# A change to a kernel

A Trainium2 kernel in Tile. Each change is traced through the code before it is run; then its result is given, and at the end why.

## The inputs

From the reference program:

~~~python
D_MODEL = 1024
BATCH = 1
SEQ = 256
DEPTH = 1
PLE_DIM = 256
D_POOL = 512
POOL_WINDOWS = (2, 4, 8, 16)
N_POOL_GROUPS = len(POOL_WINDOWS)
POOL_GROUP = D_POOL // N_POOL_GROUPS
D_ATTN = D_MODEL - D_POOL
N_HEADS = 8
HEAD_DIM = D_ATTN // N_HEADS
MOBA_BLOCK = 256
MOBA_TOPK = 3
Q_CHUNK = 32
NUM_BUCKETS = 32
MAX_DISTANCE = 128
D_FF = 2816
CONV_WIDTH = 3
EPS = 1e-6
D_IN = D_POOL + 3 * D_ATTN
DEPTH_2 = 2
N_MEM = 256
N_MIXERS = 3
HEAD_DIM_2 = 64
MIX_HEADS = 12
MIX_WIDTH = MIX_HEADS * HEAD_DIM_2
XA_HEADS = 4
XA_WIDTH = XA_HEADS * HEAD_DIM_2
OUT_IN = MIX_WIDTH + XA_WIDTH
ROPE_THETA = 500000.0
ROT_DIM = HEAD_DIM_2 // 4
LN_EPS = 1e-5
RMS_EPS = 1e-6
DEEPNORM_ALPHA = (2.0 * DEPTH_2) ** 0.25
DEEPNORM_BETA = (8.0 * DEPTH_2) ** -0.25
NSA_KV_HEADS = 4
NSA_GROUP = MIX_HEADS // NSA_KV_HEADS
NSA_KV_WIDTH = NSA_KV_HEADS * HEAD_DIM_2
CMP_LEN = 32
CMP_STRIDE = 16
CMP_HIDDEN = 128
SEL_BLOCK = 64
SEL_TOPK = 16
WINDOW = 512
NSA_QBLOCK = 32
MLA_Q_RANK = 256
def setup_inputs(seed=0):
    out = dict(first_inputs(seed))
    for name, value in second_inputs(seed + 1).items():
        if name != "x":
            out[name + "_2"] = value
    return out
def setup_inputs(seed=0):
    import zlib
    import numpy as np
    out = dict(_drawn_inputs(seed))
    spreads = {}
    factors = {'conv_b': 3.584,
     'nsa_cmp_pe_2': 6.227,
     'mla_q_norm_2': 8.0,
     'mla_kv_norm_2': 8.0,
     'moe_b_grp_2': 6.314,
     'moe_b_exp_2': 8.0}
    for name, (base, spread) in spreads.items():
        noise = np.random.default_rng([zlib.crc32(name.encode()), seed]).standard_normal(out[name].shape)
        drawn = base * np.exp(spread * noise) if base else spread * noise
        out[name] = __import__('jax').numpy.asarray(drawn.astype(out[name].dtype))
    for name, factor in factors.items():
        out[name] = (out[name] * factor).astype(out[name].dtype)
    return out
~~~

## The kernel

This version passes the check below. Parts that the changes do not touch are left out, as marked.

~~~python
import math
from contextlib import ExitStack
import numpy as np
import concourse.bass as bass
import concourse.tile as tile
from concourse import mybir
from concourse.bass import ds
F32 = mybir.dt.float32
F32R = mybir.dt.float32r
BF = mybir.dt.bfloat16
I32 = mybir.dt.int32
AF = mybir.ActivationFunctionType
OP = mybir.AluOpType
AX = mybir.AxisListType
S = 256
# ... lines 16 to 20 left out
def _columns(parts):
    at, c = {}, 0
    for name, a in parts:
        at[name] = (c, c + a.shape[1])
        c += a.shape[1]
    return at, np.ascontiguousarray(np.concatenate([a for _, a in parts], 1).astype(np.float32))
# ... lines 27 to 31 left out
def _constants():
    p = np.arange(128)
    causal = np.where(p[None, :] <= p[:, None], 0.0, NEG)
    before = (p[:, None] < p[None, :]).astype(np.float32)
# ... lines 36 to 63 left out
    slots = np.broadcast_to(np.arange(CAP, dtype=np.float32)[None, :], (128, CAP))
    at, blob = _columns([
        ("ident", np.eye(128)), ("causal", causal), ("before", before), ("perm", perm), ("inv_n", inv_n),
        ("sgn_n", sgn_n), ("rot_n", rot_n), ("inv_m", inv_m), ("sgn_m", sgn_m), ("cmp01", cmp01.reshape(128, 32)),
        ("cmpneg", cmpneg.reshape(128, 32)), ("head6", head6), ("tie", tie), ("fix", fix), ("slots", slots)])
    d = 255 - np.arange(384)
    buckets = np.zeros((33, 384), np.float32)
    buckets[_rel_bucket(d), np.arange(384)] = (d >= 0)
    buckets[32] = np.where(d >= 0, 0.0, NEG)
    return at, blob, buckets
# ... lines 74 to 76 left out
def _layout(i):
# ... lines 78 to 80 left out
    for l in range(2):
        rb[:20, l] = np.concatenate([f("moe_b_grp_2")[l], f("moe_b_exp_2")[l]])
        w = np.concatenate([f("moe_w_grp_2")[l], f("moe_w_exp_2")[l]], 1)
        rw.append(w.reshape(8, 128, 20).transpose(1, 0, 2).reshape(128, 160))
    pe = f("nsa_cmp_pe_2")[0].reshape(2, 16, 128).transpose(2, 0, 1).reshape(128, 32)
    at, vecs = _columns([
        ("g_mix_pre", _cols(f("g_mix_pre"), 8)), ("g_ffn_pre", _cols(f("g_ffn_pre"), 8)),
        ("pool_scale", _cols(f("pool_scale"), 4)), ("conv_w", _cols(f("conv_w"), 66)), ("conv_b", _cols(f("conv_b"), 22)),
        ("ln_g", _cols(f("ln_g_2"), 32)), ("ln_b", _cols(f("ln_b_2"), 32)), ("q_norm", _cols(f("mla_q_norm_2"), 2)),
        ("kv_norm", _cols(f("mla_kv_norm_2"), 1)), ("rb", rb), ("pe", pe), ("rw", np.concatenate(rw, 1)),
        ("w2", f("nsa_cmp_w2_2")[0].transpose(1, 0, 2).reshape(128, 128))])
    a = {
        "cblob": CBLOB, "buckets": BUCKETS, "vecs": vecs,
        "x": f("x")[0], "xT": f("x")[0].T, "pT": f("p")[0, 0].T, "memT": f("mem_2")[0].T,
        "positions": f("positions_2").astype(np.int32), "rel_bias": f("rel_bias"),
        "rows": np.concatenate([f("g_mix_post"), f("g_ffn_post"), f("ln_g_2").reshape(4, D), f("ln_b_2").reshape(4, D)], 0),
        "w_in": f("w_in")[0], "w_pool": f("w_pool")[0], "w_out": f("w_out")[0], "w_up": f("w_up")[0],
        "w_down": f("w_down")[0], "w_ple": f("w_ple")[0], "w_ple_gate": f("w_ple_gate")[0],
        "nsa_w_in": f("nsa_w_in_2")[0], "cmp_w1": f("nsa_cmp_w1_2")[0], "mla_w_in": f("mla_w_in_2")[0],
        "mla_w_uq": f("mla_w_uq_2")[0], "mla_w_ukv": f("mla_w_ukv_2")[0], "mem_w_kv": f("mem_w_kv_2"),
        "w_out2": f("w_out_2"), "moe_w_gate": f("moe_w_gate_2"), "moe_w_up": f("moe_w_up_2"),
        "moe_w_down": f("moe_w_down_2"),
    }
    return {k: np.ascontiguousarray(v) for k, v in a.items()}, at
ROW = {"g_mix_post": 0, "g_ffn_post": 1}
class K:
    def __init__(self, es, tc, A, vat, dbg):
        self.es, self.tc, self.nc, self.A, self.vat, self.dbg = es, tc, tc.nc, A, vat, dbg
        self.ring = es.enter_context(tc.tile_pool(name="ring", bufs=RING))
# ... lines 110 to 118 stand in the diff
            self.nc.sync.dma_start(self.dbg[name], ap)
    def ps(self, tag=None):
        if tag is None:
            self.nps += 1
            tag = "acc" if self.both and self.nps % 2 else "mm"
        return self.PS.tile([128, 512], F32, name="ps_" + tag, tag=tag)
    def load(self, src, shape):
        t = self.ring.tile(shape, F32, name="ring", tag="ring")
        self.nc.sync.dma_start(t, src)
        return t
    def chunk(self, w, r0, nr, c0, ncol):
        return self.load(w[r0:r0 + nr, c0:c0 + ncol].rearrange("(k p) f -> p k f", p=128), [128, nr // 128, ncol])
    def c(self, name):
        a, b = CAT[name]
        return self.cst[:, a:b]
    def v(self, name, i=None, n=1):
        a, b = self.vat[name]
        return self.vecs[:, a:b] if i is None else self.vecs[:, a + i:a + i + n]
    def split(self, src, view=None, n=1024):
        nc = self.nc
        hi = self.ws.tile([128, n], F32R, name="whi", tag="whi")
        lo = self.ws.tile([128, n], F32R, name="wlo", tag="wlo")
        h, l = (hi, lo) if view is None else (view(hi), view(lo))
        nc.scalar.copy(h, src)
        nc.vector.tensor_sub(l, src, h)
        return h, l
    def mm3(self, out, lhs, rhs, start, stop):
        mm = self.nc.tensor.matmul
        mm(out, lhs[0], rhs[0], start=start, stop=False)
        mm(out, lhs[0], rhs[1], start=False, stop=False)
        mm(out, lhs[1], rhs[0], start=False, stop=stop)
    def rsqrt(self, v, n):
        nc = self.nc
        i = self.small.tile([128, n], I32, name="rs_i")
        t = self.small.tile([128, n], F32, name="rs_t")
        r = self.small.tile([128, n], F32, name="rs_r")
# ... lines 155 to 157 left out
        for _ in range(3):
# ... lines 159 to 167 left out
    def rms_r(self, ss, n, dim, eps):
        m = self.small.tile([128, n], F32, name="ms")
# ... lines 170 to 181 left out
    def row_bcast(self, pool, row, name):
        t = pool.tile([128, D], F32, name=name)
        r = self.A["rows"][row:row + 1, :]
        self.nc.gpsimd.dma_start(t, bass.AP(tensor=r.tensor, offset=r.offset, ap=[[0, 128], [1, D]]))
        return t
    def setup(self):
        nc, A, keep = self.nc, self.A, self.keep
        self.cst = keep.tile([128, CBLOB.shape[1]], F32, name="cst")
        self.vecs = keep.tile([128, A["vecs"].shape[1]], F32, name="vecs")
        nc.gpsimd.dma_start(self.vecs, A["vecs"])
        nc.gpsimd.dma_start(self.cst, A["cblob"])
        self.ident = self.c("ident")
        self.ones = keep.tile([128, 128], F32, name="ones")
        nc.vector.memset(self.ones, 1.0)
        self.identb = keep.tile([128, 128], BF, name="identb")
        nc.vector.tensor_copy(self.identb, self.ident)
        self.causalb = keep.tile([128, 128], BF, name="causalb")
        nc.vector.tensor_copy(self.causalb, self.c("causal"))
        self.act = self.es.enter_context(self.tc.tile_pool(name="act", bufs=1))
        self.xres = self.es.enter_context(self.tc.tile_pool(name="xres", bufs=1))
    def act_tile(self):
        t = self.act.tile([128, 2, 8, S], F32R, name="actT", tag="actT")
# ... lines 204 to 210 stand in the diff
            nc.vector.scalar_tensor_tensor(P[:, :, :nk], sc, scale, bias, op0=OP.mult, op1=OP.add)
            nc.vector.tensor_reduce(nm, P[:, :, :nk], axis=AX.X, op=OP.max, negate=True)
            src, s = P[:, :, :nk], 1.0
        else:
            nc.vector.tensor_reduce(nm, sc, axis=AX.X, op=OP.max, negate=True)
            nc.vector.tensor_scalar(nm, nm, scale, None, op0=OP.mult)
            src, s = sc, scale
        for i in range(2):
            nc.scalar.activation(P[:, i, :nk], src[:, i], AF.Exp, bias=nm[:, i:i + 1], scale=s,
                                 accum_out=sm[:, i:i + 1])
        nc.vector.reciprocal(sm, sm)
        if coef is not None:
            nc.vector.tensor_mul(sm, sm, coef)
        for i in range(2):
            nc.vector.tensor_scalar(P[:, i, :nk], P[:, i, :nk], sm[:, i:i + 1], None, op0=OP.mult)
        return P
    def prob_t(self, P, nkt, PT, slot):
        nc = self.nc
        p = self.ps()
        for i in range(2):
            for kt in range(nkt):
                c = (i * nkt + kt) * 128
                nc.tensor.transpose(p[:, c:c + 128], P[:, i, kt * 128:(kt + 1) * 128], self.ident)
# ... lines 234 to 237 left out
            nc.scalar.copy(PT[:, :, slot(0):slot(0) + 2], pv)
        else:
            nc.scalar.copy(PT[:, :, slot(0)], pv[:, :, 0])
            nc.vector.tensor_copy(PT[:, :, slot(1)], pv[:, :, 1])
    def mixT_out(self, p, j, dst):
        self.nc.scalar.copy(dst[0][:, j], p[:, :S])
        self.nc.vector.tensor_sub(dst[1][:, j], p[:, :S], dst[0][:, j])
    def block1(self):
        nc, A, tc = self.nc, self.A, self.tc
        es = ExitStack()
        self.ws = es.enter_context(tc.tile_pool(name="ws", bufs=2))
        x = self.xres.tile([128, 2, D], F32, name="x", tag="x")
        mx = ExitStack()
        pm = mx.enter_context(tc.tile_pool(name="mixer", bufs=1))
        pt = mx.enter_context(tc.tile_pool(name="mixtmp", bufs=2))
        self.aw = pt
# ... lines 254 to 266 stand in the diff
        nc.vector.tensor_scalar(R, pr[:, :S], 1.0 / D, 1e-6, op0=OP.mult, op1=OP.add)
        nc.scalar.activation(R, R, AF.Sqrt)
        nc.vector.reciprocal(R, R)
        pr2 = self.ps()
        for t in range(2):
            nc.tensor.transpose(pr2[:, t * 128:(t + 1) * 128], R[:, t * 128:(t + 1) * 128], self.ident)
            nc.vector.tensor_copy(r_tok[:, t:t + 1], pr2[:, t * 128:t * 128 + 1])
        def proj(c0, evac):
            for c in range(2):
                w = self.chunk(A["w_in"], 0, D, c0 + 256 * c, 256)
                for j in range(2):
                    wv = self.split(w[:, :, j * 128:(j + 1) * 128], lambda a: a.rearrange("p (k f) -> p k f", k=8))
                    p = self.ps()
                    for k in range(8):
# ... lines 281 to 290 stand in the diff
                r = slice(64 * s, 64 * s + 64)
                nc.vector.tensor_mul(kz[r, 2 * j + s], p[r], R[r])
        proj(1024, k_evac)
        pv = [self.ps() for _ in range(2)]
        for c in range(2):
            w = self.chunk(A["w_in"], 512 * c, 512, 1536, 512)
            for kk in range(2):
                wv = self.split(w[:, 2 * kk:2 * kk + 2], lambda a: a.rearrange("p (k f) -> p k f", k=2))
                for j in range(2):
                    k = 4 * c + 2 * kk + j
                    for t in range(2):
                        ts_ = slice(t * 128, t * 128 + 128)
# ... lines 303 to 326 stand in the diff
                nk = 128 * (qt + 1)
                s = self.ps()
                sv = s.rearrange("p (i k) -> p i k", i=2)[:, :, :nk]
# ... lines 330 to 338 stand in the diff
            w_ = 2 << g
            cur, width = u[:, g], 1
            while width < w_:
                nxt = pt.tile([128, S], F32, name="win", tag="win")
                nc.vector.tensor_copy(nxt[:, :width], cur[:, :width])
                nc.vector.tensor_add(nxt[:, width:], cur[:, width:], cur[:, :S - width])
                cur, width = nxt, 2 * width
            f = CAT["fix"][0] + 15 * g
            nc.vector.tensor_mul(cur[:, :w_ - 1], cur[:, :w_ - 1], self.cst[:, f:f + w_ - 1])
            pl = pt.tile([128, S], F32, name="pl", tag="pl")
            nc.vector.scalar_tensor_tensor(pl, cur, 1.0 / w_, u[:, g], op0=OP.mult, op1=OP.subtract)
            pp = self.ps()
            nc.tensor.matmul(pp[:, :S], wp[:, g], pl, start=True, stop=True)
            sc = self.v("pool_scale", g)
            nc.scalar.activation(mixT[0][:, g], pp[:, :S], AF.Copy, scale=sc)
            nc.vector.scalar_tensor_tensor(mixT[1][:, g], pp[:, :S], sc, mixT[0][:, g], op0=OP.mult, op1=OP.subtract)
        self.show("mixT", mixT[0].bitcast(F32))
        nc.gpsimd.dma_start(x, A["x"].rearrange("(t p) d -> p t d", p=128))
        gpost = self.row_bcast(pm, 0, "gpost")
        Y = self.out_proj(A["w_out"], mixT)
        self.rms_residual(pt, x, Y, gpost)
        self.show("x1", x)
        mx.close()
        fx = ExitStack()
        pf = fx.enter_context(tc.tile_pool(name="ffn", bufs=1))
        pg = fx.enter_context(tc.tile_pool(name="ffntmp", bufs=2))
        xn = pf.tile([128, 2, D], F32, name="xn")
        for t in range(2):
            ss = self.small.tile([128, 1], F32, name="ss")
            nc.scalar.activation(xn[:, t], x[:, t], AF.Square, accum_out=ss)
            r = self.rms_r(ss, 1, D, 1e-6)
            nc.vector.tensor_scalar(xn[:, t], x[:, t], r, None, op0=OP.mult)
        h = self.act_tile()
        def evac(k, p):
            g = self.v("g_ffn_pre", k)
            nc.scalar.activation(h[0][:, k], p, AF.Copy, scale=g)
            nc.vector.scalar_tensor_tensor(h[1][:, k], p, g, h[0][:, k], op0=OP.mult, op1=OP.subtract)
        self.transposed(xn, evac)
        gpost = self.row_bcast(pf, 1, "gpost")
        self.both = False
        Y = [[self.ps("acc") for _ in range(2)] for _ in range(2)]
        for c in range(11):
            wg = self.chunk(A["w_up"], 0, D, 256 * c, 256)
            wu = self.chunk(A["w_up"], 0, D, 2816 + 256 * c, 256)
            ah = pg.tile([128, 2, S], F32R, name="ah")
            al = pg.tile([128, 2, S], F32R, name="al")
            for j in range(2):
                ft = 2 * c + j
                pgv = []
                for w in (wg, wu):
                    wv = self.split(w[:, :, j * 128:(j + 1) * 128], lambda a: a.rearrange("p (k f) -> p k f", k=8))
                    p = self.ps()
                    for k in range(8):
                        self.mm3(p[:, :S], (wv[0][:, k], wv[1][:, k]), (h[0][:, k], h[1][:, k]), k == 0, k == 7)
                    pgv.append(p)
                pgt, pvl = pgv
                cv = pg.tile([128, S], F32, name="cv")
                nc.scalar.activation(cv, pgt[:, :S], AF.Identity, scale=self.v("conv_w", 44 + ft), bias=self.v("conv_b", ft))
                nc.vector.scalar_tensor_tensor(cv[:, 1:], pgt[:, :S - 1], self.v("conv_w", 22 + ft), cv[:, 1:], op0=OP.mult, op1=OP.add)
                nc.vector.scalar_tensor_tensor(cv[:, 2:], pgt[:, :S - 2], self.v("conv_w", ft), cv[:, 2:], op0=OP.mult, op1=OP.add)
                ge = pg.tile([128, S], F32, name="ge")
                nc.scalar.activation(ge, cv, AF.Gelu_apprx_tanh)
                nc.vector.tensor_mul(ge, ge, pvl[:, :S])
                nc.scalar.copy(ah[:, j], ge)
                nc.vector.tensor_sub(al[:, j], ge, ah[:, j])
            wd = self.chunk(A["w_down"], 256 * c, 256, 0, D)
            for j in range(2):
                wv = self.split(wd[:, j])
                for t in range(2):
                    ts_ = slice(t * 128, t * 128 + 128)
                    for n in range(2):
                        ns = slice(n * 512, n * 512 + 512)
                        self.mm3(Y[t][n], (ah[:, j, ts_], al[:, j, ts_]), (wv[0][:, ns], wv[1][:, ns]),
                                 c + j == 0, c == 10 and j == 1)
        self.both = True
# ... lines 414 to 419 stand in the diff
        nc.gpsimd.dma_start(pTr, A["pT"].rearrange("(k p) t -> p k t", p=128))
        ph = pe.tile([128, 2, S], F32R, name="ph")
        pl = pe.tile([128, 2, S], F32R, name="pl")
        nc.scalar.copy(ph, pTr)
        nc.vector.tensor_sub(pl, pTr, ph)
        pw = pe.tile([128, 2, D], F32, name="pw")
        wple = self.chunk(A["w_ple"], 0, 256, 0, D)
        PW = [[self.ps() for _ in range(2)] for _ in range(2)]
        for k in range(2):
            wv = self.split(wple[:, k])
            for t in range(2):
                ts_ = slice(t * 128, t * 128 + 128)
                for n in range(2):
                    ns = slice(n * 512, n * 512 + 512)
                    self.mm3(PW[t][n], (ph[:, k, ts_], pl[:, k, ts_]), (wv[0][:, ns], wv[1][:, ns]), k == 0, k == 1)
# ... lines 435 to 437 left out
        h = self.act_tile()
# ... lines 439 to 443 left out
        for t in range(2):
            for n in range(2):
                ns = slice(n * 512, n * 512 + 512)
                sg = pe.tile([128, 512], F32, name="sg", bufs=2)
                nc.scalar.activation(sg, Z[t][n], AF.Sigmoid)
                nc.vector.tensor_mul(sg, sg, pw[:, t, ns])
                nc.vector.tensor_add(x[:, t, ns], x[:, t, ns], sg)
        self.show("x3", x)
        ex.close()
        es.close()
        return x
    def pv(self, o, PT, vs):
        mm = self.nc.tensor.matmul
        for s in range(2):
            mm(o[64 * s:64 * s + 64, :S], vs[s][:, 0], PT[:, s, 0:2], start=True, stop=False)
        for s in range(2):
            mm(o[64 * s:64 * s + 64, 128:S], vs[s][:, 1], PT[:, s, 2], start=False, stop=True)
    def out_proj(self, w, hT):
        Y = [[self.ps("acc") for _ in range(2)] for _ in range(2)]
        for n in range(2):
            for c in range(2):
                wc = self.chunk(w, 512 * c, 512, 512 * n, 512)
                for kk in range(2):
                    wv = self.split(wc[:, 2 * kk:2 * kk + 2], lambda a: a.rearrange("p (k f) -> p k f", k=2))
                    for j in range(2):
                        k = 4 * c + 2 * kk + j
                        for t in range(2):
                            ts_ = slice(t * 128, t * 128 + 128)
                            self.mm3(Y[t][n], (hT[0][:, k, ts_], hT[1][:, k, ts_]), (wv[0][:, j], wv[1][:, j]), k == 0, k == 7)
        return Y
    def rms_residual(self, pool, x, Y, g):
        nc = self.nc
        for t in range(2):
            sq = pool.tile([128, 512], F32, name="rr_sq", tag="rr")
            ss = self.small.tile([128, 2], F32, name="ss2")
            for n in range(2):
                nc.scalar.activation(sq, Y[t][n], AF.Square, accum_out=ss[:, n:n + 1])
            s1 = self.small.tile([128, 1], F32, name="ss1")
            nc.vector.tensor_add(s1, ss[:, 0:1], ss[:, 1:2])
            r = self.rms_r(s1, 1, D, 1e-6)
            for n in range(2):
                ns = slice(n * 512, n * 512 + 512)
                tmp = pool.tile([128, 512], F32, name="rr_t", tag="rr")
                nc.vector.scalar_tensor_tensor(tmp, Y[t][n], r, g[:, ns], op0=OP.mult, op1=OP.mult)
                nc.vector.tensor_add(x[:, t, ns], x[:, t, ns], tmp)
    def rope_tables(self):
        nc, A, keep = self.nc, self.A, self.keep
# ... lines 491 to 494 left out
        with self.tc.tile_pool(name="rope", bufs=1) as pr:
            pi = pr.tile([128, S], I32, name="pi")
            p = A["positions"]
            nc.gpsimd.dma_start(pi, bass.AP(tensor=p.tensor, offset=p.offset, ap=[[0, 128], [1, S]]))
# ... lines 499 to 502 left out
            def sincos(inv):
# ... lines 504 to 524 left out
                nc.scalar.activation(cs, b, AF.Sin, scale=-1.0, bias=half_pi)
# ... lines 526 to 547 left out
    def tproj256(self, w, c0, h, dst):
        nc = self.nc
        wc = self.chunk(w, 0, D, c0, 256)
        ps = [self.ps() for _ in range(2)]
# ... lines 552 to 560 left out
    def mem_kv(self, l, pool):
        nc, A = self.nc, self.A
# ... lines 563 to 565 left out
        with self.tc.tile_pool(name=f"mem{l}", bufs=1) as pm:
            mh = pm.tile([128, 8, S], F32R, name="mh")
            ml = pm.tile([128, 8, S], F32R, name="ml")
# ... lines 569 to 579 left out
    def cross(self, xq, mixT):
        nc = self.nc
        mkz, mv = self.mem
        for j in range(2):
            PT = self.aw.tile([128, 2, 2, S], F32, name="PTx", tag="PT", bufs=self.ptb)
            for qt in range(2):
# ... lines 586 to 588 left out
                P = self.softmax_pair(sv, 256, scale=0.125)
                p = self.ps()
                for i in range(2):
                    for kt in range(2):
                        cc = (i * 2 + kt) * 128
                        nc.tensor.transpose(p[:, cc:cc + 128], P[:, i, kt * 128:(kt + 1) * 128], self.ident)
# ... lines 595 to 602 left out
            self.mixT_out(o, 6 + j, mixT)
    def nsa(self, x):
        nc, A, tc = self.nc, self.A, self.tc
        es = ExitStack()
        self.ws = es.enter_context(tc.tile_pool(name="ws_n", bufs=2))
        self.mem_kv(0, es.enter_context(tc.tile_pool(name="mkv_n", bufs=1)))
        pn = es.enter_context(tc.tile_pool(name="nsa", bufs=1))
        pt = es.enter_context(tc.tile_pool(name="nsat", bufs=2))
        self.aw = pt
        h = self.act_tile()
# ... lines 613 to 617 left out
        def rope(p, outs, C, Sg, n):
# ... lines 619 to 625 left out
            for dst, r in outs:
# ... lines 627 to 665 left out
        for i, c0 in ((0, 768), (1, 1024)):
            kc = pn.tile([128, 2, S], F32, name="kc", tag="kc", bufs=2)
            self.fproj(W, c0, 256, h, lambda j, p, kc=kc: nc.scalar.copy(kc[:, j], p))
            kp = pn.tile([128, 4, 128], F32, name="kp", tag="kp", bufs=2)
# ... lines 670 to 673 left out
            bt = pn.tile([128, 16, 64], F32, name="blk", tag="blk", bufs=2)
# ... lines 675 to 679 left out
            blk.append(bt)
# ... lines 681 to 708 left out
        for c in range(2):
            hv = pn.tile([128, 6, 16], F32, name="hv", tag="hv", bufs=2)
# ... lines 711 to 721 left out
        for qt in range(2):
# ... lines 723 to 730 left out
            mx = self.small.tile([128, 12], F32, name="cmx")
            sm = self.small.tile([128, 12], F32, name="csm")
            nc.vector.tensor_add(sc, p[:, :192].rearrange("p (h n) -> p h n", h=12), neg)
            nc.vector.tensor_reduce(mx, sc, axis=AX.X, op=OP.max)
            nc.vector.tensor_sub(sc, sc, mx.unsqueeze(2).to_broadcast([128, 12, 16]))
            nc.scalar.activation(sc, sc, AF.Exp, scale=0.125)
            nc.vector.tensor_mul(sc, sc, m01)
            nc.vector.tensor_reduce(sm, sc, axis=AX.X, op=OP.add)
            nc.vector.tensor_scalar(sm, sm, 1e-30, None, op0=OP.max)
            nc.vector.reciprocal(sm, sm)
            nc.vector.tensor_mul(sm, sm, gates[:, qt, :, 0])
            nc.vector.tensor_mul(sc, sc, sm.unsqueeze(2).to_broadcast([128, 12, 16]))
            p = self.ps()
            scf = sc.rearrange("p h n -> p (h n)")
            for c in range(2):
                nc.tensor.transpose(p[:96, c * 128:(c + 1) * 128], scf[:, c * 96:(c + 1) * 96], self.ident)
            nc.scalar.copy(PcT[:, :, qt * 128:(qt + 1) * 128], p[:96, :256].rearrange("p (c q) -> p c q", c=2))
        mixT = self.act_tile()
        for j in range(6):
            o = self.ps("acc")
            PTs = []
            for s in range(2):
                hd = 2 * j + s
                c, r = divmod(hd, 6)
                kv = hd // 3
                qi = q[:, 3 * c + r % 3]
                PT = pt.tile([128, 2, 3, 128], F32, name="PT", tag="PT", bufs=self.ptb)
                PTs.append(PT)
                for qt in range(2):
                    nk = 128 * (qt + 1)
                    sp = self.ps("mm")
                    sv = sp.rearrange("p (i k) -> p i k", i=2)[:, :, :nk]
                    nc.tensor.matmul(sv, qi[:, qt * 128:qt * 128 + 128], kall[:, kv, :, :nk], start=True, stop=False)
                    for i in range(2):
                        nc.tensor.matmul(sv[:, i, nk - 128:], self.identb, self.causalb, start=False, stop=(i == 1))
                    P = self.softmax_pair(sv, nk, coef=gates[:, qt, hd, 1:3], scale=0.125)
                    self.prob_t(P, qt + 1, PT, (lambda kt: 0) if qt == 0 else (lambda kt: 1 + kt))
            mm = nc.tensor.matmul
            for s in range(2):
                hd = 2 * j + s
                c, r = divmod(hd, 6)
                mm(o[64 * s:64 * s + 64, :S], vb[:96, c, r], PcT[:, c], start=True, stop=False)
            for i in range(2):
                for s in range(2):
                    kv = (2 * j + s) // 3
                    mm(o[64 * s:64 * s + 64, :S], vs[:, i, 0, kv * 64:kv * 64 + 64], PTs[s][:, i, 0:2], start=False, stop=False)
                for s in range(2):
                    kv = (2 * j + s) // 3
                    mm(o[64 * s:64 * s + 64, 128:S], vs[:, i, 1, kv * 64:kv * 64 + 64], PTs[s][:, i, 2], start=False, stop=(i == 1))
            self.mixT_out(o, j, mixT)
        self.cross(xq, mixT)
        self.show("mix0", mixT[0].bitcast(F32))
        self.residual_ln(pt, x, self.out_proj(A["w_out2"][0], mixT))
        es.close()
    def mla(self, x):
        nc, A, tc = self.nc, self.A, self.tc
        es = ExitStack()
        self.ws = es.enter_context(tc.tile_pool(name="ws_m", bufs=2))
        self.mem_kv(1, es.enter_context(tc.tile_pool(name="mkv_m", bufs=1)))
        pn = es.enter_context(tc.tile_pool(name="mla", bufs=1))
        pt = es.enter_context(tc.tile_pool(name="mlat", bufs=2))
        self.aw = pt
        h = self.act_tile()
# ... lines 794 to 808 left out
        sq = pn.tile([128, 3, S], F32, name="sqm")
        def lat(i, p, gain):
            nc.scalar.activation(sq[:, i], p, AF.Square)
# ... lines 812 to 844 left out
        R = []
        for tiles, dim in (((0, 1), 256), ((2,), 128)):
            p = self.ps()
            for i in tiles:
                nc.tensor.matmul(p[:, :S], self.ones, sq[:, i], start=(i == tiles[0]), stop=(i == tiles[-1]))
# ... lines 850 to 853 left out
            R.append(r)
        r_kv = pn.tile([128, 2], F32, name="r_kv")
        p = self.ps()
        for t in range(2):
            nc.tensor.transpose(p[:, t * 128:(t + 1) * 128], R[1][:, t * 128:(t + 1) * 128], self.ident)
            nc.vector.tensor_copy(r_kv[:, t:t + 1], p[:, t * 128:t * 128 + 1])
        TR = pn.tile([128, S], F32, name="TR")
        nc.vector.tensor_mul(TR, self.Tq, R[0])
        wu = self.load(A["mla_w_ukv"], [128, 1536]).rearrange("p (h a f) -> p a h f", h=12, a=2)
        v = pn.tile([128, 2, 12, 64], F32, name="v")
        for a in range(2):
            for hb in range(2):
                wv = self.split(wu[:, a, 6 * hb:6 * hb + 6], lambda z: z.rearrange("p (h f) -> p h f", h=6), n=384)
                if a == 0:
                    for i in range(3):
# ... lines 869 to 873 left out
                        nc.vector.tensor_mul(kall[:64, hd:hd + 2], p[:64].rearrange("p (s q) -> p s q", s=2),
                                             R[1][:64].unsqueeze(1).to_broadcast([64, 2, S]))
# ... lines 876 to 897 left out
        mixT = self.act_tile()
        scale = 1.0 / math.sqrt(96.0)
        for j in range(6):
            PT = pt.tile([128, 2, 3, 128], F32, name="PT", tag="PT", bufs=self.ptb)
            for qt in range(2):
                nk = 128 * (qt + 1)
                sp = self.ps()
                sv = sp.rearrange("p (i k) -> p i k", i=2)[:, :, :nk]
# ... lines 906 to 908 left out
                P = self.softmax_pair(sv, nk, scale=scale)
                self.prob_t(P, qt + 1, PT, (lambda kt: 0) if qt == 0 else (lambda kt: 1 + kt))
            o = self.ps()
            self.pv(o, PT, [v[:, :, 2 * j + s] for s in range(2)])
            self.mixT_out(o, j, mixT)
        self.cross(xq, mixT)
        self.show("mix1", mixT[0].bitcast(F32))
        self.residual_ln(pt, x, self.out_proj(A["w_out2"][1], mixT))
        es.close()
    def residual_ln(self, pool, x, Y):
        nc = self.nc
        for t in range(2):
            st = self.small.tile([128, 2, 6], F32, name="ln_st")
            mv = self.small.tile([128, 2], F32, name="ln_mv")
            for n in range(2):
                ns = slice(n * 512, n * 512 + 512)
                nc.vector.scalar_tensor_tensor(x[:, t, ns], x[:, t, ns], ALPHA, Y[t][n], op0=OP.mult, op1=OP.add)
                nc.vector.bn_stats(st[:, n], x[:, t, ns])
            nc.vector.bn_aggr(mv, st)
            ve = self.small.tile([128, 1], F32, name="ln_ve")
# ... lines 929 to 931 left out
    def moe(self, l, x):
        nc, A, tc = self.nc, self.A, self.tc
        es = ExitStack()
        pn = es.enter_context(tc.tile_pool(name=f"moe{l}", bufs=1))
        pt = es.enter_context(tc.tile_pool(name=f"moet{l}", bufs=2))
# ... lines 937 to 939 left out
        xT = pn.tile([128, 8, S], F32, name="xT")
        self.transposed(x, lambda k, p: nc.scalar.activation(xT[:, k], p, AF.Identity, scale=lng(k), bias=lnb(k)))
        rw = self.v("rw")[:, 160 * l:160 * l + 160].rearrange("p (k n) -> p k n", k=8)
        p = self.ps()
        for k in range(8):
            nc.tensor.matmul(p[:20, :S], rw[:, k], xT[:, k], start=(k == 0), stop=(k == 7))
        lT = pn.tile([20, S], F32, name="lT")
        nc.scalar.activation(lT, p[:20, :S], AF.Identity, bias=self.v("rb")[:20, l:l + 1], scale=1.0)
# ... lines 948 to 992 left out
        nc.gpsimd.tensor_copy(befb, self.c("before"))
# ... lines 994 to 1008 left out
        nc.vector.tensor_mul(w, ex[:, 2:10].rearrange("p (t g) e -> p t (g e)", t=2), self_)
        s2 = pn.tile([128, 2, 2], F32, name="s2")
        nc.vector.tensor_reduce(s2[:, 0], w, axis=AX.X, op=OP.add)
        nc.vector.tensor_reduce(s2[:, 1], ex[:, 0:2], axis=AX.X, op=OP.add)
        nc.vector.tensor_mul(s2[:, 0], s2[:, 0], s2[:, 1])
        nc.vector.reciprocal(s2[:, 0], s2[:, 0])
        gate = pn.tile([128, 2, 16], F32, name="gate")
        nc.vector.tensor_mul(gate, w, s2[:, 0].unsqueeze(2).to_broadcast([128, 2, 16]))
        ghl = pn.tile([128, 2, 16, 2], F32R, name="ghl")
        nc.scalar.copy(ghl[:, :, :, 0], gate)
        nc.vector.tensor_sub(ghl[:, :, :, 1], gate, ghl[:, :, :, 0])
        self.show(f"gate{l}", gate)
        slots = self.c("slots").unsqueeze(1).to_broadcast([128, 2, CAP])
        def places(pr):
            Sp = pt.tile([128, 2, 128], F32R, name="Sp", bufs=3)
            for t in range(2):
                nc.vector.tensor_tensor(Sp[:, t].rearrange("p (e c) -> p e c", e=2), slots,
                                        pos[:, t, 2 * pr:2 * pr + 2].unsqueeze(2).to_broadcast([128, 2, CAP]), op=OP.is_equal)
            return Sp
        self.both = False
        F = [[self.ps("acc") for _ in range(2)] for _ in range(2)]
        for pr in range(8):
            Sp = places(pr)
            xg = pt.tile([128, 8, 128], F32, name="xg")
            for d4 in range(2):
                p = self.ps()
                for dd in range(4):
                    dsl = slice((4 * d4 + dd) * 128, (4 * d4 + dd) * 128 + 128)
                    o = p[:, dd * 128:dd * 128 + 128]
                    for t in range(2):
                        nc.tensor.matmul(o, xh[:, t, dsl], Sp[:, t], start=(t == 0), stop=False)
                        nc.tensor.matmul(o, xl[:, t, dsl], Sp[:, t], start=False, stop=(t == 1))
                for dd in range(4):
                    k = 4 * d4 + dd
                    nc.scalar.activation(xg[:, k], p[:, dd * 128:dd * 128 + 128], AF.Identity, scale=lng(k), bias=lnb(k))
            p = self.ps()
            for t in range(2):
                nc.tensor.matmul(p[:, 256:260], Sp[:, t], ghl[:, t, 2 * pr:2 * pr + 2].rearrange("p e h -> p (e h)"),
                                 start=(t == 0), stop=(t == 1))
            for t in range(2):
# ... lines 1049 to 1051 left out
            gw = self.small.tile([128, 1], F32, name="gw")
# ... lines 1053 to 1056 left out
            for w_ in ("moe_w_gate", "moe_w_up"):
# ... lines 1058 to 1066 left out
                gu.append(p)
# ... lines 1068 to 1079 left out
            yp = [self.ps() for _ in range(2)]
# ... lines 1081 to 1083 left out
                        nc.tensor.matmul(yp[n][64 * e:64 * e + 64], hT[:, k, 64 * e:64 * e + 64],
                                         wd[k // 2, e][:, k % 2, n * 512:n * 512 + 512], start=(k == 0), stop=(k == 3))
            yh = pt.tile([128, 2, 512], F32R, name="yh", bufs=1)
            yl = pt.tile([128, 2, 512], F32R, name="yl", bufs=1)
            for n in range(2):
                nc.scalar.copy(yh[:, n], yp[n])
                nc.vector.tensor_sub(yl[:, n], yp[n], yh[:, n])
            for t in range(2):
                for n in range(2):
                    st = ST[:, t * 128:t * 128 + 128]
                    nc.tensor.matmul(F[t][n], st, yh[:, n], start=(pr == 0), stop=False)
                    nc.tensor.matmul(F[t][n], st, yl[:, n], start=False, stop=(pr == 7))
            if pr == 0:
                g, b = self.row_bcast(pn, 2 + 2 * l, "lg"), self.row_bcast(pn, 6 + 2 * l, "lb")
                for t in range(2):
                    nc.gpsimd.tensor_mul(x[:, t], x[:, t], g)
                    nc.gpsimd.tensor_add(x[:, t], x[:, t], b)
            if pr == 1:
                self.overflow(l, pn, pt, x, xT, gate, pos, over)
        self.both = True
        self.residual_ln(pt, x, F)
        es.close()
    def overflow(self, l, pn, pt, x, xT, gate, pos, over):
        nc, A, tc = self.nc, self.A, self.tc
        og = pn.tile([128, 16, 2], F32, name="og")
        nc.vector.scalar_tensor_tensor(og.rearrange("p e t -> p t e"), pos, CAP - 0.5, gate, op0=OP.is_gt, op1=OP.mult)
        rv = nc.values_load(over[0:1, 0:1], min_val=0, max_val=1)
        with tc.If(rv > 0):
            with tc.For_i(0, 16) as e:
                oge = pn.tile([128, 2], F32, name="oge")
                nc.vector.tensor_copy(oge, og[:, ds(e, 1)].rearrange("p e t -> p (e t)"))
                hd = pt.tile([128, 8, 128], F32, name="xg")
                hdv = hd.rearrange("p k c -> p (k c)").rearrange("p (t f) -> p t f", t=2)
# ... lines 1117 to 1123 stand in the diff
                        nc.sync.dma_start(wt, A[w][l].rearrange("e d f -> (e d) f")[ds(e * D + k * 128, 128), :])
                        for t in range(2):
                            nc.tensor.matmul(ps[w, t], xT[:, k, t * 128:t * 128 + 128], wt, start=(k == 0), stop=(k == 7))
                for t in range(2):
                    nc.scalar.activation(hdv[:, t], ps["moe_w_gate", t], AF.Silu)
# ... lines 1129 to 1139 stand in the diff
                        nc.sync.dma_start(wt, A["moe_w_down"][l].rearrange("e f d -> (e f) d")[ds(e * 512 + k * 128, 128), n * 512:n * 512 + 512])
                        for t in range(2):
                            nc.tensor.matmul(ps[t][n], hT[:, 4 * t + k], wt, start=(k == 0), stop=(k == 3))
                for t in range(2):
                    for n in range(2):
                        ns = slice(n * 512, n * 512 + 512)
                        nc.vector.scalar_tensor_tensor(x[:, t, ns], ps[t][n], 1.0 / ALPHA, x[:, t, ns], op0=OP.mult, op1=OP.add)
    def finish(self, x, out):
        nc = self.nc
        with self.tc.tile_pool(name="fin", bufs=1) as pn:
            g, b = self.row_bcast(pn, 2 + 3, "lg"), self.row_bcast(pn, 6 + 3, "lb")
            for t in range(2):
                nc.vector.tensor_mul(x[:, t], x[:, t], g)
                nc.vector.tensor_add(x[:, t], x[:, t], b)
                nc.sync.dma_start(out[t * 128:t * 128 + 128], x[:, t])
def body(tc, A, out, vat, dbg=None, stage=9):
    def stop(x):
        tc.nc.sync.dma_start(out.rearrange("(t p) d -> p t d", p=128), x)
# ... lines 1158 to 1164 stand in the diff
        k.nsa(x)
        if stage == 2:
            return stop(x)
        k.moe(0, x)
        if stage == 3:
            return stop(x)
        k.mla(x)
        if stage == 4:
            return stop(x)
        k.moe(1, x)
        k.finish(x, out)
def kernel(**inputs):
    import concourse.bacc as _bacc
    from concourse.bass_utils import run_bass_kernel_spmd as _run
    nc = _bacc.Bacc("TRN2", target_bir_lowering=False, num_devices=1)
    lay, vat = _layout(inputs)
    arrays = {f"in_{k}_dram": v for k, v in lay.items()}
    A = {k: nc.dram_tensor(f"in_{k}_dram", v.shape, mybir.dt.from_np(v.dtype), kind="ExternalInput").ap()
# ... lines 1183 to 1188 left out
~~~

## The check

Each version is built for the chip and then run in the instruction-level simulator with its race detector on. The run must end, and the outputs must be finite and agree with the reference within bounds. A version can fail by a data race, a semaphore race, a deadlock, NaN or inf, wrong values, a read of memory that it has not written, or a refusal by the build. The simulator fills memory that was never written with NaN and refuses most reads of bytes that still belong to an earlier tile. Tile gives a tile its slot at its first write; tiles of one tag take their slots in the order in which the code first writes them, while other ready work may be reordered; a deadlock over slots is found when the kernel is built.

## Change 1, to the kernel above

~~~diff
--- before.py
+++ after.py
@@ -110,9 +110,9 @@
         self.keep = es.enter_context(tc.tile_pool(name="keep", bufs=1))
         self.PS = es.enter_context(tc.tile_pool(name="ps", bufs=4, space=bass.MemoryType.PSUM))
         self.dram = es.enter_context(tc.tile_pool(name="dram", bufs=1, space=bass.MemoryType.DRAM))
-        self.small = es.enter_context(tc.tile_pool(name="small", bufs=3))
+        self.small = es.enter_context(tc.tile_pool(name="small", bufs=8))
+        self.ptb = 2
         self.nps = 0
-        self.ptb = 2
         self.both = True
     def show(self, name, ap):
         if name in self.dbg:
@@ -204,7 +204,7 @@
         return t[:, 0], t[:, 1]
     def softmax_pair(self, sc, nk, coef=None, bias=None, scale=1.0):
         nc = self.nc
-        P = self.aw.tile([128, 2, 256], F32, name="prob", tag="prob")
+        P = self.aw.tile([128, 2, 256], F32, name="prob", tag="prob", bufs=4)
         nm = self.small.tile([128, 2], F32, name="nm")
         sm = self.small.tile([128, 2], F32, name="sm")
         if bias is not None:
@@ -254,13 +254,28 @@
         xT = pm.tile([128, 8, S], F32, name="xT", tag="xT")
         nc.sync.dma_start(xT, A["xT"].rearrange("(k p) t -> p k t", p=128))
         h = self.act_tile()
-        sq = pm.tile([128, 8, S], F32, name="sq", tag="bias")
+        relb = pm.tile([33, 8], F32, name="relb")
+        nc.vector.memset(relb, 1.0)
+        nc.gpsimd.dma_start(relb[:32], A["rel_bias"])
+        bk = pm.tile([33, 384], F32, name="bk")
+        nc.gpsimd.dma_start(bk, A["buckets"])
+        pb = self.ps()
+        nc.tensor.matmul(pb[:8, :384], relb, bk, start=True, stop=True)
+        tab = pm.tile([8, 384], F32, name="tab")
+        nc.vector.tensor_copy(tab, pb[:8, :384])
+        scr = self.dram.tile([8, 384], F32, name="scr")
+        nc.gpsimd.dma_start(scr, tab)
+        skew = self.dram.tile([128, 8, 384], F32, name="skew")
+        nc.gpsimd.dma_start(skew, bass.AP(tensor=scr.tensor, offset=scr.offset, ap=[[0, 128], [384, 8], [1, 384]]))
+        bias = pm.tile([128, 8, S], F32, name="bias")
+        nc.gpsimd.dma_start(bias, bass.AP(tensor=skew.tensor, offset=skew.offset + 127, ap=[[8 * 384 - 1, 128], [384, 8], [1, S]]))
+        sq = pm.tile([128, 8, S], F32, name="sq", tag="kz")
         pr = self.ps()
         for k in range(8):
             g = self.v("g_mix_pre", k)
             nc.scalar.activation(h[0][:, k], xT[:, k], AF.Copy, scale=g)
             nc.vector.scalar_tensor_tensor(h[1][:, k], xT[:, k], g, h[0][:, k], op0=OP.mult, op1=OP.subtract)
-            nc.gpsimd.tensor_mul(sq[:, k], xT[:, k], xT[:, k])
+            nc.vector.tensor_mul(sq[:, k], xT[:, k], xT[:, k])
             nc.tensor.matmul(pr[:, :S], self.ones, sq[:, k], start=(k == 0), stop=(k == 7))
         R = pm.tile([128, S], F32, name="R")
         r_tok = pm.tile([128, 2], F32, name="r_tok")
@@ -281,10 +296,9 @@
                         self.mm3(p[:, :S], (wv[0][:, k], wv[1][:, k]), (h[0][:, k], h[1][:, k]), k == 0, k == 7)
                     evac(2 * c + j, p[:, :S])
         q = pm.tile([128, 4, S], F32, name="q")
-        kz = pm.tile([128, 8, S], F32, name="kz")
+        kz = pm.tile([128, 8, S], F32, name="kz", tag="kz")
         nc.gpsimd.memset(kz, 0.0)
         v = pm.tile([128, 2, 512], F32, name="v")
-        u = pm.tile([128, 4, S], F32, name="u")
         proj(512, lambda j, p: nc.vector.tensor_mul(q[:, j], p, R))
         def k_evac(j, p):
             for s in range(2):
@@ -303,24 +317,8 @@
                         self.mm3(pv[t], (h[0][:, k, ts_], h[1][:, k, ts_]), (wv[0][:, j], wv[1][:, j]), k == 0, k == 7)
         for t in range(2):
             nc.scalar.activation(v[:, t], pv[t], AF.Copy, scale=r_tok[:, t:t + 1])
-        proj(0, lambda j, p: nc.vector.tensor_mul(u[:, j], p, R))
-        self.show("u", u)
-        relb = pm.tile([33, 8], F32, name="relb")
-        nc.vector.memset(relb, 1.0)
-        nc.gpsimd.dma_start(relb[:32], A["rel_bias"])
-        bk = pm.tile([33, 384], F32, name="bk")
-        nc.gpsimd.dma_start(bk, A["buckets"])
-        pb = self.ps()
-        nc.tensor.matmul(pb[:8, :384], relb, bk, start=True, stop=True)
-        tab = pm.tile([8, 384], F32, name="tab")
-        nc.vector.tensor_copy(tab, pb[:8, :384])
-        scr = self.dram.tile([8, 384], F32, name="scr")
-        nc.sync.dma_start(scr, tab)
-        skew = self.dram.tile([128, 8, 384], F32, name="skew")
-        nc.sync.dma_start(skew, bass.AP(tensor=scr.tensor, offset=scr.offset, ap=[[0, 128], [384, 8], [1, 384]]))
-        bias = pm.tile([128, 8, S], F32, name="bias", tag="bias")
-        nc.sync.dma_start(bias, bass.AP(tensor=skew.tensor, offset=skew.offset + 127, ap=[[8 * 384 - 1, 128], [384, 8], [1, S]]))
-        mixT = self.act_tile()
+        outs = []
+        self.both = False
         for j in range(4):
             PT = pt.tile([128, 2, 3, 128], F32, name="PT", tag="PT", bufs=self.ptb)
             for qt in range(2):
@@ -330,9 +328,16 @@
                 nc.tensor.matmul(sv, q[:, j, qt * 128:qt * 128 + 128], kz[:, 2 * j:2 * j + 2, :nk], start=True, stop=True)
                 P = self.softmax_pair(sv, nk, bias=bias[:, 2 * j:2 * j + 2, (128 - 128 * qt):], scale=0.125)
                 self.prob_t(P, qt + 1, PT, (lambda kt: 0) if qt == 0 else (lambda kt: 1 + kt))
-            o = self.ps()
+            o = self.ps("acc")
             self.pv(o, PT, [v[:, :, (2 * j + s) * 64:(2 * j + s) * 64 + 64] for s in range(2)])
-            self.mixT_out(o, 4 + j, mixT)
+            outs.append(o)
+        u = pm.tile([128, 4, S], F32, name="u")
+        proj(0, lambda j, p: nc.vector.tensor_mul(u[:, j], p, R))
+        self.show("u", u)
+        mixT = self.act_tile()
+        for j in range(4):
+            self.mixT_out(outs[j], 4 + j, mixT)
+        self.both = True
         wp = pm.tile([128, 4, 128], F32, name="wp")
         nc.gpsimd.dma_start(wp, A["w_pool"].rearrange("g c d -> c g d"))
         for g in range(4):
@@ -414,6 +419,7 @@
         self.rms_residual(pg, x, Y, gpost)
         self.show("x2", x)
         fx.close()
+        self.rope_tables()
         ex = ExitStack()
         pe = ex.enter_context(tc.tile_pool(name="ple", bufs=1))
         pTr = pe.tile([128, 2, S], F32, name="pTr")
@@ -1117,7 +1123,7 @@
                 ps = {}
                 for w in ("moe_w_gate", "moe_w_up"):
                     for t in range(2):
-                        ps[w, t] = self.ps("mm")
+                        ps[w, t] = self.ps()
                 for w in ("moe_w_gate", "moe_w_up"):
                     for k in range(8):
                         wt = pt.tile([128, 512], F32, name="hd")
@@ -1129,11 +1135,11 @@
                     nc.vector.scalar_tensor_tensor(hdv[:, t], hdv[:, t], oge[:, t:t + 1], ps["moe_w_up", t], op0=OP.mult, op1=OP.mult)
                 hT = pt.tile([128, 8, 128], F32, name="xg")
                 for t in range(2):
-                    p = self.ps("mm")
+                    p = self.ps()
                     for k in range(4):
                         nc.tensor.transpose(p[:, k * 128:k * 128 + 128], hdv[:, t, k * 128:k * 128 + 128], self.ident)
                     nc.vector.tensor_copy(hT[:, 4 * t:4 * t + 4], p.rearrange("p (k c) -> p k c", k=4))
-                ps = [[self.ps("mm") for _ in range(2)] for _ in range(2)]
+                ps = [[self.ps() for _ in range(2)] for _ in range(2)]
                 for k in range(4):
                     for n in range(2):
                         wt = pt.tile([128, 512], F32, name="hd")
@@ -1158,7 +1164,6 @@
     with ExitStack() as es:
         k = K(es, tc, A, vat, dbg or {})
         k.setup()
-        k.rope_tables()
         x = k.block1()
         if stage == 1:
             return stop(x)
~~~

### Trace

1. The hunks in order.
 - `small` goes from `bufs=3` to 8. `self.ptb = 2` only moves by a line.
 - Tag `prob` gets `bufs=4` at 2 KiB per slot.
 - The bias-table chain (`relb`, `bk`, `pb`, `tab`, `scr`, `skew`, `bias`) moves ahead of the norm, and its three later DMAs move from `nc.sync` to `nc.gpsimd`. `sq` leaves tag `bias` for tag `kz`, and its multiply moves from gpsimd to vector.
 - `kz` takes tag `kz`.
 - The `u` projection moves behind attention. `both` becomes False there, and four `o` tiles stay in tag `acc`. `mixT` is allocated later.
 - `rope_tables()` moves from `body` into `block1`, after `fx.close()`.
 - `overflow` uses `self.ps()` in place of `self.ps("mm")`.

2. Early bias chain: is every byte written before it is read?
 - `memset(relb, 1.0)` writes 33 rows, then the DMA overwrites rows 0..31, so row 32 stays 1.0. The matmul contracts 33 rows and writes `pb[:8, :384]`, 1536 bytes, inside one 2 KiB bank.
 - `tensor_copy(tab, pb[:8, :384])` reads exactly those columns.
 - `skew` row p, head h, column c sits at 3072p + 384h + c. The bias read sits at 127 + 3071p + 384h + k. At p=0, k=0 this is column 127. At p=127, k=0 it is column 0 of row 127. At p=0, k=255 it is column 382, below 384. Every index stays inside its row and head.

3. The same chain on the GpSimd queue: the Trainium skill's DMA page says two DMAs on one queue are not ordered, so `scr` to `skew` to `bias` needs completion waits.
 - The tiles `scr` and `skew` come from the `dram` pool. The hand-built patterns carry `tensor=scr.tensor` and `tensor=skew.tensor`, so each read names the tensor that the previous DMA wrote, and Tile generates the wait. Queue order is not what orders them.
 - Legality: all three are plain float32 copies with a contiguous last dimension. The SBUF destination `bias` steps partitions only in dim 0. `skew` and `bias` are at most about 1024 runs each, or 64 per engine if spread over 16. That page puts the descriptor rings in an SBUF carveout, and the counts are modest against it.

4. Can the gpsimd queue stall in a cycle? The `scr` DMA waits for `tab`, which waits for `pb`, which waits for `relb` and `bk`. Those come from earlier gpsimd DMAs and a vector memset. The next gpsimd compute, `memset(kz, 0.0)`, is not an input of that chain. No cycle.

5. Tag `kz`, one slot of 8 KiB: `sq` is written first, at `tensor_mul(sq[:, k], ...)`. `kz` is first written by the memset.
 - The last reader of `sq` is the ones matmul at k=7, which needs only `xT` and `self.ones`. It runs with nothing of `kz` pending, so the slot frees and the memset waits for it.
 - `bias` is now alone in its slot, so its early DMA does not collide with `sq`. Two 8 KiB slots exist before and after, so this hunk does not grow the pool.
 - The vector multiply of two SBUF inputs reads the same tile `xT`, hence the same start quadrant.

6. PSUM during attention: 4 `mm` plus 4 `acc` slots make 8 banks.
 - Before attention, `pv` holds one slot of each tag. The two activations into `v` read them, and both are released.
 - j=0: with `both` False, `s` and the `prob_t` tile use `mm`, and `o` takes the first `acc` slot. j=1 and j=2 take the next two, and j=3 takes the last. All four `acc` slots are then held.
 - Does anything ask for a fifth `acc` before a release? `proj(0)` calls `self.ps()` with `both` False, giving `mm`. Its tiles are read one at a time into `u`. `mixT_out(outs[j], ...)` then reads all four outs before `self.both = True`. The first `acc` request from the pooling loop, and the four of `out_proj`, come after in code. This closes.
 - Each `o` has its own bank, and `pv` is unchanged: starts for both halves, then the accumulating parts.

7. Tag `actT`, one slot shared by `h` and `mixT`: the last reads of `h` are now the matmuls of `proj(0)`. `mixT` is first written by `scalar.copy(dst[0][:, j], ...)` in `mixT_out`, after that projection. Had `mixT_out` stayed in the attention loop, it would have waited on readers coded later. The outs held in PSUM are what avoids this. `proj(0)` needs no `actT` or `acc` slot, so the wait is finite.
 - Columns: attention writes `mixT` 4..7 and pooling writes 0..3, so all eight are present for `out_proj`.
 - `R` and `u` have their own slots in `pm`, which closes only at `mx.close()`.

8. Parity of `nps`: four untagged calls vanish in attention, an even number. `ps("acc")` does not count. The overflow adds 4 + 2 + 4 = 10, also even. A moved `pb` only shifts which tags serve the short-lived tiles between its new and old places. The mm/acc mix of later phases stays the same on entry, so the `PW` block allocates as before.

9. Overflow: `moe` sets `self.both = False` before the `pr` loop, and `overflow` is called at `pr == 1`, before `self.both = True`. So `self.ps()` returns `mm`, the same tag as before. `F` keeps the four `acc` slots undisturbed.

10. `rope_tables` in its new place: does it need anything gone, or does an earlier reader exist?
 - It ran before `self.ws` and `self.aw` existed, so it depends on neither. It draws from `keep` and a short `rope` pool, opened after `fx` closes and closed before `ex` opens, so nesting holds.
 - The late `keep` tiles are not new in kind. `setup` opened `act` and `xres` before the old call too, and `small` gains names as late as `gw`.
 - `self.Tq` is read in `mla`. The printed part of `block1` reads no rope table, and `nsa` starts after `block1` returns. The body's middle lines are left out.

11. `prob` with `bufs=4`: `softmax_pair` is its only allocator, so the count is consistent. The cost is 4 KiB in each attention phase.

12. `small` with `bufs=8`: the printed widths are 1 to 12 floats per tag, so five extra copies of each come to a few KiB in all. The widths passed to `rsqrt` and `rms_r` in left-out lines, `RING`, and much of the `nsa` and `mla` pools are not printed, so the total cannot be formed. For the mixer, the printed tiles give roughly 46 KiB in `pm` and 22 KiB in `pt`, with 16 each for `ws` and `actT` and 8 for `x`. That leaves ample room for a ring of several 8 KiB slots under the 208 KiB the Trainium skill's SBUF page gives.
 - More slots only relax waits. Each small tile is still written before it is read.

13. Weighing: no ordering, slot or index fault was found. The riskiest new access is the set of four `acc` tiles held across `proj(0)`, closed by `self.both = False` with the `mixT_out` loop standing before `self.both = True`. What remains is space in phases whose tiles are not printed, where `small` and `prob` grow. The forecast is a pass, with a build refusal for space as the main alternative.

Verdict before the run: it passes the check (chance of passing: 80 in 100).

### Result

The version passed the check.

## Why change 1 passed

A near version deadlocked:

~~~text
DeadlockException: Deadlock detected!
Tile Sp_6476 (needed by I-6477, InstTensorTensor from kernel.py::1022) is waiting for a slot of tag 'Sp' (without tag= or offset=, a tile's tag is its name) of pool 'moet0' (bufs=3); all of that tag's slots are held by Sp_6008, Sp_6164, Sp_6320.
Tile ps_5883 (needed by I-5867, BassTileConditionalBlock from kernel.py::1106) is waiting for a slot of tag 'ps' (without tag= or offset=, a tile's tag is its name) of pool 'ps' (bufs=8); only 4 of that tag's slots are held (by ps_5527, ps_5528, ps_5529, ps_5530), but this control-flow block can't start until as many are free as its body uses.
[cut]
~~~

From that version to this one (the hunks that bear on the fault; 8 others are left out):

~~~diff
--- before.py
+++ after.py
@@ -109,13 +109,18 @@
         self.ring = es.enter_context(tc.tile_pool(name="ring", bufs=RING))
         self.keep = es.enter_context(tc.tile_pool(name="keep", bufs=1))
-        self.PS = es.enter_context(tc.tile_pool(name="ps", bufs=8, space=bass.MemoryType.PSUM))
+        self.PS = es.enter_context(tc.tile_pool(name="ps", bufs=4, space=bass.MemoryType.PSUM))
         self.dram = es.enter_context(tc.tile_pool(name="dram", bufs=1, space=bass.MemoryType.DRAM))
         self.small = es.enter_context(tc.tile_pool(name="small", bufs=8))
         self.ptb = 2
+        self.nps = 0
+        self.both = True
     def show(self, name, ap):
         if name in self.dbg:
             self.nc.sync.dma_start(self.dbg[name], ap)
-    def ps(self):
-        return self.PS.tile([128, 512], F32, name="ps", tag="ps")
+    def ps(self, tag=None):
+        if tag is None:
+            self.nps += 1
+            tag = "acc" if self.both and self.nps % 2 else "mm"
+        return self.PS.tile([128, 512], F32, name="ps_" + tag, tag=tag)
     def load(self, src, shape):
         t = self.ring.tile(shape, F32, name="ring", tag="ring")
@@ -1023,5 +1032,6 @@
                                         pos[:, t, 2 * pr:2 * pr + 2].unsqueeze(2).to_broadcast([128, 2, CAP]), op=OP.is_equal)
             return Sp
-        F = [[self.ps() for _ in range(2)] for _ in range(2)]
+        self.both = False
+        F = [[self.ps("acc") for _ in range(2)] for _ in range(2)]
         for pr in range(8):
             Sp = places(pr)
@@ -1097,4 +1107,5 @@
             if pr == 1:
                 self.overflow(l, pn, pt, x, xT, gate, pos, over)
+        self.both = True
         self.residual_ln(pt, x, F)
         es.close()
~~~

The place easiest to break is the conditional block in `overflow`. It now calls plain `self.ps()`, while the four `F` accumulators stay open until `residual_ln(pt, x, F)`, coded after it.

The near version gave all PSUM tiles one tag of 8 slots. Its message states the deciding rule: "this control-flow block can't start until as many are free as its body uses". It lists four held slots, ps_5527 to ps_5530, which are likely `F`. The body makes 4 + 2 + 4 = 10 requests on that tag, so it evidently needed more than the four slots left. `F` cannot be released before the block, so neither can proceed. The `Sp` wait, with all three slots held, is likely a consequence.

In the passing version `self.both = False` stands before `for pr in range(8)`, and `self.both = True` only after it. In `tag = "acc" if self.both and self.nps % 2 else "mm"`, every untagged call in the block therefore becomes `mm`. The pool's `bufs=4` caps that tag at four slots. `F` takes `self.ps("acc")` and holds none of them, so the block can get all four `mm` slots once earlier short-lived tiles are read.

The same split lets four `o` tiles wait in `acc` across `proj(0)`, whose tiles use `mm`.

On a chip. No chip run of this version is shown, and a pass in the simulator leaves that open.

The trace in hindsight. The forecast was right. Step 9 decided it: `overflow` runs while `both` is False, gets `mm`, and leaves `F` in `acc`. It did not state that a control-flow block needs its slots free before it starts; that rule comes from the message. Step 6 closed the other PSUM risk, the four held `o` tiles. Steps 8, 10 and 12 rested partly on left-out lines: any PSUM calls inside `rope_tables`, its early readers, and the `nsa`, `mla` and `RING` space. The result settles that the kernel fits and that the moved tables are ready in time for the check. Step 13 ranked the `acc` tiles held across `proj(0)` as riskiest, while the near version broke at the overflow block.

To carry over. When PSUM tags are merged, split or renamed around a Tile conditional block, compare the slots of each tag that the block's body uses with those held by tiles released only after the block.
